# A change to a kernel

A Trainium2 kernel in Tile. Each change is traced through the code before it is run; then its result is given, and at the end why.

## The inputs

From the reference program:

~~~python
D_MODEL = 1024
BATCH = 1
SEQ = 256
DEPTH = 2
MEM_LEN = 256
CHUNK = 64
Q_BLOCK = 128
ROPE_THETA = 10000.0
EPS = 1e-6
NEG_BIG = -1e30
DIFF_HEADS = 8
DIFF_HD = 64
DIFF_VD = 2 * DIFF_HD
DIFF_W = DIFF_HEADS * DIFF_VD
LRU_W = D_MODEL
LRU_BLOCKS = 8
LRU_BW = LRU_W // LRU_BLOCKS
CONV_W = 4
RG_C = 8.0
XATTN_HEADS = 4
XATTN_HD = D_MODEL // XATTN_HEADS
XATTN_W = XATTN_HEADS * XATTN_HD
N_BRANCH = 3
D_FF = 4 * D_MODEL
IN_SPLITS = (
    2 * DIFF_HEADS * DIFF_HD,
    2 * DIFF_HEADS * DIFF_HD,
    DIFF_W,
    LRU_W,
    LRU_W,
    XATTN_W,
    N_BRANCH * D_MODEL,
)
N_IN = sum(IN_SPLITS)
DEPTH_2 = 1
HEAD_DIM = 64
N_SB = 4
N_MOBA = 4
N_FOX = 4
N_DSA = 4
BRANCH_W = 4 * HEAD_DIM
N_BRANCH_2 = 4
MOBA_BLOCK = 256
MOBA_TOPK = 3
MOBA_Q_CHUNK = 32
DSA_TOPK = 256
IDX_HEADS = 8
IDX_DIM = 32
T5_BUCKETS = 32
T5_MAX_DIST = 128
D_FF_2 = 2816
CONV_W_2 = 3
RMS_EPS = 1e-6
NEG_BIG_2 = -1e30
P_IN = int(sum(IN_SIZES))
_drawn_inputs = setup_inputs
def setup_inputs(seed=0):
    out = dict(first_inputs(seed))
    for name, value in second_inputs(seed + 1).items():
        if name != "x":
            out[name + "_2"] = value
    return out
def setup_inputs(seed=0):
    import zlib
    import numpy as np
    out = dict(_drawn_inputs(seed))
    spreads = {}
    factors = {'norm_mem': 5.793,
     'rg_ba': 5.621,
     'rg_bi': 2.695,
     'norm_mix_g_2': 6.228,
     'norm_ffn_g_2': 7.435,
     'norm_final_g_2': 8.051,
     'fox_b_f_2': 8.0,
     'conv_b_2': 28.933}
    for name, (base, spread) in spreads.items():
        noise = np.random.default_rng([zlib.crc32(name.encode()), seed]).standard_normal(out[name].shape)
        drawn = base * np.exp(spread * noise) if base else spread * noise
        out[name] = __import__('jax').numpy.asarray(drawn.astype(out[name].dtype))
    for name, factor in factors.items():
        out[name] = (out[name] * factor).astype(out[name].dtype)
    return out
~~~

## The kernel

This version passes the check below. Parts that the changes do not touch are left out, as marked.

~~~python
import math
import numpy as np
import concourse.bass as bass
import concourse.tile as tile
from concourse import mybir
F = mybir.dt.float32
FR = mybir.dt.float32r
BF = mybir.dt.bfloat16
AF = mybir.ActivationFunctionType
OP = mybir.AluOpType
AX = mybir.AxisListType
D = 1024
# ... lines 13 to 41 left out
NPAR = _param_layout()
# ... lines 43 to 76 left out
def arrays(**inp):
    g = {k: np.asarray(v) for k, v in inp.items()}
    a = {}
    par = np.zeros((128, NPAR), np.float32)
# ... lines 81 to 83 left out
    for l in range(DEPTH):
# ... lines 85 to 88 left out
        put("nme", l, _feat(g["norm_mem"][l]))
# ... lines 90 to 112 left out
    put("nm2", 0, _feat(g["norm_mix_g_2"][0]))
    put("nf2", 0, _feat(g["norm_ffn_g_2"][0]))
# ... lines 115 to 117 left out
    a["par"] = par
# ... lines 119 to 135 left out
    a["up2"] = np.ascontiguousarray(
# ... lines 137 to 145 left out
    a["memT"] = np.ascontiguousarray(g["mem"][0].T.reshape(8, 128, S).transpose(1, 0, 2))
    a.update(constants())
    return a
def plan():
# ... lines 150 to 174 left out
    out += [("up2", j) for j in range(NT2)]
# ... lines 176 to 178 left out
class Prog:
    AHEAD = 2
    STAGE = 3
    SEGS = 3
    GAP = 2
    def __init__(self, tc, A, out, pools, dbg=None):
        self.tc, self.nc, self.A, self.out, self.dbg = tc, tc.nc, A, out, dbg
        self.cp, self.wp, self.sp, self.kp, self.pp, self.dp = pools
        self.plan = plan()
        self.pos = self.dpos = self.spos = 0
        self.staged, self.split = {}, {}
        self.pend, self.light, self.heavy = [], [], []
# ... lines 191 to 196 stand in the diff
        return self.pp.tile([128, 512], F, tag="ps", name="ps")
    def small(self, n, name="sm"):
        return self.sp.tile([128, n], F, tag="sm", name=name)
    def pump(self, limit=None):
        nc = self.nc
        while self.spos < min(self.pos + self.AHEAD + 1, len(self.plan), limit or 1 << 30):
            while self.dpos < min(self.spos + self.STAGE, len(self.plan)):
                key, j = self.plan[self.dpos]
                n = self.A[key].shape[2]
                w = self.wp.tile([128, 2048], F, tag="ws", bufs=self.STAGE, name="ws")
# ... lines 207 to 212 stand in the diff
                    f()
            w, n = self.staged.pop(self.spos)
            hi = self.wp.tile([128, 2048], FR, tag="wh", bufs=self.AHEAD + 1, name="wh")
            lo = self.wp.tile([128, 2048], FR, tag="wl", bufs=self.AHEAD + 1, name="wl")
            e = n // 4 if self.spos < 4 else n
            for o in range(0, n, e):
                nc.scalar.activation(hi[:, o:o + e], w[:, o:o + e], AF.Copy)
                nc.vector.tensor_sub(lo[:, o:o + e], w[:, o:o + e], hi[:, o:o + e].bitcast(F))
            self.split[self.spos] = (hi, lo)
            self.spos += 1
    def take(self, key, j):
        assert self.plan[self.pos] == (key, j), (self.plan[self.pos], key, j)
        r = self.split.pop(self.pos)
        self.pos += 1
        return r
    def run_light(self):
        for g in list(self.light):
            if next(g, "end") == "end":
                self.light.remove(g)
    def spawn(self, g, prio=5, gap=None):
        self.heavy.append([prio, self.clock, g, gap or self.GAP])
        self.heavy.sort(key=lambda h: h[0])
# ... lines 235 to 248 left out
            e()
    def step(self, mm, ev=None, early=False):
        if early:
            self.pump()
        self.flush()
        self.run_light()
        self.run_heavy()
# ... lines 256 to 268 stand in the diff
        def g():
            while key not in ok:
                yield
            fn()
        self.light.append(g())
    def later(self, fn, n=1):
        def g():
            for _ in range(n):
                yield
            fn()
        self.light.append(g())
# ... lines 280 to 282 left out
        mm(out, lhsT=l[0], rhs=r[1], start=False, stop=False, skip_group_check=True)
        mm(out, lhsT=l[1], rhs=r[0], start=False, stop=stop, skip_group_check=True)
    def mm_w(self, bank, w, X, nk=8, p0=0, first=True, last=True, kstride=256, c0=0):
        for k in range(nk):
            p, i = divmod(k, 2)
            r = (X[0][p0 + p][:, i, :], X[1][p0 + p][:, i, :])
            for t in range(2):
# ... lines 290 to 295 stand in the diff
            r = (w[0][:, k * cols:(k + 1) * cols], w[1][:, k * cols:(k + 1) * cols])
            for t in range(2):
# ... lines 298 to 303 stand in the diff
        if scale is None:
            nc.scalar.activation(hi, src, AF.Copy)
            nc.vector.tensor_sub(lo, src, hi.bitcast(F))
        else:
            nc.scalar.activation(hi, src, AF.Copy, scale=scale)
            nc.vector.scalar_tensor_tensor(lo, src, scale, hi.bitcast(F), op0=OP.mult, op1=OP.subtract)
        return hi, lo
    def hilo_g(self, src, gcols):
        nc = self.nc
        hi, lo = self.t(FR, name="hi"), self.t(FR, name="lo")
        for i in range(2):
            nc.scalar.activation(hi[:, i, :], src[:, i, :], AF.Copy, scale=gcols[i])
        for i in range(2):
            nc.vector.scalar_tensor_tensor(lo[:, i, :], src[:, i, :], gcols[i], hi[:, i, :].bitcast(F),
                                           op0=OP.mult, op1=OP.subtract)
        return hi, lo
    def square(self, src):
        sq = self.t(name="sq")
        self.nc.scalar.activation(sq, src, AF.Square)
        return sq
    def par(self, nm, l, j):
        o, _ = PCOLS[nm, l]
        return self.P[:, o + j:o + j + 1]
    def sumsq(self, bank, sq, first, last):
        n = sq.shape[1]
        for i in range(n):
            for t in range(2):
                self.nc.tensor.matmul(bank[:, t:t + 1], lhsT=sq[:, i, t * 128:(t + 1) * 128], rhs=self.ones,
                                      start=first and i == 0 and t == 0, stop=last and i == n - 1,
                                      skip_group_check=True)
    def fold(self, a, b=None):
        if b is None:
# ... lines 336 to 338 left out
    def rstd(self, out, src, n, inv):
        v = self.small(n, name="v")
        self.nc.vector.tensor_scalar(v, src, inv, EPS, op0=OP.mult, op1=OP.add)
        self.nc.gpsimd.tensor_tensor(out, v, self.mhalf[:, :n], op=OP.pow)
    def spread(self, bank, rs, R):
        for t in range(2):
            self.nc.tensor.transpose(bank[:, 256 + t * 128:256 + (t + 1) * 128],
                                     rs[:, t:t + 1].to_broadcast([128, 128]), self.ident)
        self.nc.scalar.activation(R, bank[:, 256:], AF.Copy)
    def normtiles(self, name):
        rs = self.cp.tile([128, 2], F, tag="rs", bufs=4, name="rs" + name)
        R = self.cp.tile([128, 256], F, tag="R", bufs=4, name="R" + name)
        return rs, R
    def dump(self, name, t, rows=128):
        if self.dbg is not None and name in self.dbg:
# ... lines 354 to 359 stand in the diff
        cst = cp.tile([128, 960], F, name="cst")
        lamv = self.t(name="lamv").rearrange("p a b -> p (a b)")
        def load_mem(ps):
            for p in ps:
                nc.sync.dma_start(out=self.mem[p], in_=A["memT"][:, 2 * p:2 * p + 2, :])
        def load_x():
            nc.sync.dma_start(out=lamv, in_=bass.AP(tensor=A["lamv"].tensor, offset=A["lamv"].offset,
# ... lines 367 to 375 stand in the diff
        self.anti = cst[:, 128:256]
        self.rope = cst[:, 256:512].rearrange("p (t c) -> p t c", t=2)
        self.causal_f = cst[:, 512:640]
        self.ones = cp.tile([128, 1], F, name="ones")
        nc.vector.memset(self.ones, 1.0)
        self.mhalf = cp.tile([128, 16], F, name="mhalf")
        nc.vector.memset(self.mhalf, -0.5)
# ... lines 383 to 387 left out
        self.zeros = cp.tile([128, 256], F, name="zeros")
        nc.gpsimd.memset(self.zeros, 0.0)
    def setup2(self):
# ... lines 391 to 395 left out
        self.neglam = cp.tile([128, 2], F, name="neglam")
        self.sublng = cp.tile([128, 2], F, name="sublng")
        pr = self.t(name="pr").rearrange("p a b -> p (a b)")
        lv = lamv.rearrange("p (l j a) -> p l j a", l=2, j=4)
        dot = self.small(4)
        for l in range(2):
            for j in range(2):
                nc.vector.tensor_mul(pr[:, :64], lv[:, l, 2 * j, :], lv[:, l, 2 * j + 1, :])
                nc.vector.tensor_reduce(dot[:, 2 * l + j:2 * l + j + 1], pr[:, :64], axis=AX.X, op=OP.add)
        ex = self.small(4)
        nc.scalar.activation(ex, dot, AF.Exp)
        for l in range(2):
# ... lines 408 to 410 left out
            nc.vector.tensor_scalar(self.sublng[:, l:l + 1], self.par("sub", l, 0), 1.0 - li, None, op0=OP.mult)
        self.hb = cp.tile([128, 2, 40], F, name="hb")
        self.sp2 = cp.tile([128, 2, 8], F, name="sp2")
        self.sp4 = cp.tile([128, 2, 8], F, name="sp4")
        for l in range(2):
            o, _ = PCOLS["bg", l]
            nc.vector.tensor_scalar(self.hb[:, l, 0:24], self.P[:, o:o + 24], 0.5, None, op0=OP.mult)
            o, _ = PCOLS["rba", l]
            nc.vector.tensor_scalar(self.hb[:, l, 24:40], self.P[:, o:o + 16], 0.5, None, op0=OP.mult)
            o, _ = PCOLS["rla", l]
            lam = self.P[:, o:o + 8]
            sp = self.small(8)
# ... lines 423 to 435 left out
    def softplus_neg(self, out, lam, n):
        nc = self.nc
        a, e, w, z = (self.small(n) for _ in range(4))
        nc.scalar.activation(a, lam, AF.Abs)
        nc.scalar.activation(e, a, AF.Exp, scale=-1.0)
        self.log1p_exp(out, e, w, z)
        nc.vector.tensor_scalar(a, lam, -1.0, 0.0, op0=OP.mult, op1=OP.max)
        nc.vector.tensor_add(out, out, a)
    def mem_split(self, l):
        out = []
        for p in range(4):
            out.append(self.hilo_g(self.mem[p], [self.par("nme", l, 2 * p + i) for i in range(2)]))
            if p % 2 and self.spos < 2:
                self.pump(self.spos + 1)
        return tuple(zip(*out))
    def kvk(self, l, M, K):
        for j in range(4):
            bank = self.ps()
            def mm(j=j, bank=bank):
                self.mm_w(bank, self.take(f"kvk{l}", j), M)
            def ev(j=j, bank=bank):
                K[j] = self.t(name="Km")
                self.nc.vector.tensor_mul(K[j], bank.rearrange("p (a b) -> p a b", a=2),
                                          self.Rm[:, None, :].to_broadcast([128, 2, 256]))
            yield mm, lambda ev=ev: self.when(self.mok, "R", ev)
    def kvv(self, l, M, V):
        for c in range(2):
            banks = [self.ps(), self.ps()]
            for half in range(2):
                def mm(c=c, half=half, banks=banks):
                    self.mm_x(banks, self.take(f"kvv{l}", 2 * c + half), M, half)
                def ev(c=c, banks=banks):
                    for t in range(2):
                        V[c, t] = self.t(name="Vm", shape=(128, 512))
                        self.nc.scalar.activation(V[c, t], banks[t], AF.Copy, scale=self.rsm[:, t:t + 1])
                yield mm, ((lambda ev=ev: self.when(self.mok, "rs", ev)) if half else None)
    def rope_ev(self, bank, t, rs, dst):
        nc = self.nc
        z = bank.rearrange("p (g h c) -> p g h c", g=8, h=2)
        cosb = self.rope[:, t, None, 0:64].to_broadcast([128, 8, 64])
        o = self.t(name="rz", shape=(128, 512))
        ov = o.rearrange("p (g h c) -> p g h c", g=8, h=2)
        r = rs[:, t:t + 1]
        m = self.t(name="rm", shape=(128, 512))
# ... lines 480 to 482 left out
        for h in range(2):
            sb = self.rope[:, t, None, 64 + 32 * h:96 + 32 * h].to_broadcast([128, 8, 32])
            nc.vector.scalar_tensor_tensor(mv[:, :, h, :], z[:, :, 1 - h, :], r, sb, op0=OP.mult, op1=OP.mult)
        nc.vector.tensor_add(o, o, m)
        def tr():
            pt = self.ps()
            for j in range(4):
                nc.tensor.transpose(pt[:, j * 128:(j + 1) * 128], o[:, j * 128:(j + 1) * 128], self.ident)
            for j in range(2):
                nc.scalar.activation(dst[j][:, :, t * 128:(t + 1) * 128],
                                     pt[:, j * 256:(j + 1) * 256].rearrange("p (a b) -> p a b", a=2), AF.Copy)
        self.later(tr, 2)
    def attn_pair(self, l, p, Q, K, V, Y):
# ... lines 496 to 498 left out
        mx, nb, ls, r = (self.sp.tile([128, 8], F, tag="at", bufs=24, name="at") for _ in range(4))
        ee, PT = {}, {}
        yb = [None]
        def scores(h):
            c0 = 4 * h
            for c in range(2):
                s = self.ps()
# ... lines 506 to 512 left out
                e = self.t(name="e", shape=(128, 512))
                for t in range(2):
                    o, n = 128 * t, 128 * (t + 1)
                    j = c0 + 2 * c + t
                    nc.vector.tensor_reduce(mx[:, j:j + 1], s[:, o:o + n], axis=AX.X, op=OP.max)
# ... lines 518 to 536 left out
        def transp(h):
            a = ee[h, 0]
            pt = self.ps()
            for j in range(3):
                nc.tensor.transpose(pt[:, j * 128:(j + 1) * 128], a[:, j * 128:(j + 1) * 128], self.ident)
            PT[h] = self.t(name="PT", shape=(128, 512))
            nc.scalar.activation(PT[h][:, :384], pt[:, :384], AF.Copy)
        def pv(h):
            if h == 0:
                yb[0] = self.ps()
# ... lines 547 to 566 left out
        sq = self.t(name="ysq", shape=(128, 512))
# ... lines 568 to 579 left out
    def mem_head(self, h, q, K, V, Y):
# ... lines 581 to 598 left out
        pt = self.ps()
# ... lines 600 to 604 left out
        nc.scalar.activation(PT, pt.rearrange("p (a b) -> p a b", a=2), AF.Copy)
        yield
        o = self.ps()
# ... lines 608 to 612 left out
        Y[h] = self.hilo(o.rearrange("p (a b) -> p a b", a=2))
    def lru_ev(self, l, p, bank, st):
# ... lines 615 to 617 left out
        for i in range(2):
            n = 2 * p + i
            nc.scalar.activation(xc[:, i, :], z[:, i, :], AF.Identity, scale=self.par("cw", l, 24 + n),
                                 bias=self.par("cb", l, n))
        for j in range(1, 4):
            for i in range(2):
                n = 2 * p + i
                nc.vector.scalar_tensor_tensor(xc[:, i, j:], z[:, i, :256 - j], self.par("cw", l, (3 - j) * 8 + n),
# ... lines 626 to 628 left out
    def lru_gates(self, l, p, st):
        nc = self.nc
        xc = st["xc", p]
        br, bi = self.ps(), self.ps()
# ... lines 633 to 639 left out
        for i in range(2):
            n = 2 * p + i
            c = slice(i * 256, (i + 1) * 256)
            nc.scalar.activation(ti[:, i, :], bi[:, c], AF.Tanh, scale=0.5, bias=self.hb[:, l, 32 + n:33 + n])
            nc.scalar.activation(s[:, i, :], br[:, c], AF.Tanh, scale=0.5, bias=self.hb[:, l, 24 + n:25 + n])
            nc.scalar.activation(a0[:, i, :], s[:, i, :], AF.Exp, scale=self.sp4[:, l, n:n + 1],
                                 bias=self.sp4[:, l, n:n + 1])
            nc.scalar.activation(s[:, i, :], s[:, i, :], AF.Tanh, scale=self.sp2[:, l, n:n + 1],
# ... lines 648 to 660 left out
    def lru_root(self, l, st):
# ... lines 662 to 664 left out
        for p in range(4):
# ... lines 666 to 671 left out
            st["Y"][p] = self.hilo(u)
    def gelu_ev(self, p, bank, st):
# ... lines 674 to 680 left out
        nc.scalar.activation(w, w, AF.Tanh, scale=math.sqrt(2.0 / math.pi))
        nc.vector.scalar_tensor_tensor(w, w, 1.0, z, op0=OP.add, op1=OP.mult)
        st["gy", p] = w
    def wstep(self, key, j, X, ev, early=False, **kw):
        bank = self.ps()
        self.step(lambda: self.mm_w(bank, self.take(key, j), X, **kw), (lambda: ev(bank)) if ev else None, early)
    def wpair(self, key, j, X, ev, early=False):
        banks = [self.ps(), self.ps()]
        def mm():
            w = [self.take(key, j), self.take(key, j + 1)]
            for p in range(4):
                for bank, ww in zip(banks, w):
                    for i in range(2):
                        k = 2 * p + i
                        r = (X[0][p][:, i, :], X[1][p][:, i, :])
                        for t in range(2):
# ... lines 697 to 702 stand in the diff
        self.step(mm, evs, early)
    def post_chunk(self, j, bank, post, box):
        b = bank.rearrange("p (a b) -> p a b", a=2)
        sq = self.square(b)
        if j < 3:
            y = box["y", j] = self.t(name="yg")
            for i in range(2):
                self.nc.scalar.activation(y[:, i, :], b[:, i, :], AF.Copy, scale=self.par(*post, 2 * j + i))
        else:
            box["y", j] = b
        self.sum_chunk(j, sq, box)
    def sum_chunk(self, j, sq, box):
        if j == 0:
            box["sq"] = sq
        elif j < 3:
            self.fold(box["sq"], sq)
            if j == 2:
                self.fold(box["sq"])
        else:
            def acc():
                bank = box["bank"] = self.ps()
                self.sumsq(bank, box["sq"][:, 0:1, :], True, False)
                self.sumsq(bank, sq, False, True)
                rs = self.cp.tile([128, 2], F, tag="rs", bufs=4, name="rsp")
                v = self.small(2, name="v")
                self.nc.vector.tensor_scalar(v, bank[:, :2], 1.0 / D, None, op0=OP.mult)
                if "q2" in box:
                    self.nc.vector.tensor_mul(v, v, box["q4"])
                self.nc.vector.tensor_scalar(v, v, EPS, None, op0=OP.add)
                self.nc.gpsimd.tensor_tensor(rs, v, self.mhalf[:, :2], op=OP.pow)
# ... lines 733 to 739 stand in the diff
        return R
    def post_norm(self, box, post, pre, nxt):
        nc = self.nc
        while "rs" not in box:
            yield
        R = self.spread_box(box)
        def grow(p, r):
            y, x, hi = box["y", p], self.X[p], nxt["hi"][p]
            if p < 3:
                t, c = y, slice(*r)
                nc.vector.tensor_mul(t[:, c, :], y[:, c, :],
                                     R[:, None, :].to_broadcast([128, r[1] - r[0], 256]))
            else:
                t, c = self.t(name="yt"), slice(*r)
                for i in range(*r):
                    nc.vector.scalar_tensor_tensor(t[:, i, :], y[:, i, :], self.par(*post, 2 * p + i), R,
                                                   op0=OP.mult, op1=OP.mult)
            nc.vector.tensor_add(x[:, c, :], x[:, c, :], t[:, c, :])
            for i in range(*r):
                nc.scalar.activation(hi[:, i, :], x[:, i, :], AF.Copy, scale=self.par(*pre, 2 * p + i))
        def low(p, r):
            for i in range(*r):
                nc.vector.scalar_tensor_tensor(nxt["lo"][p][:, i, :], self.X[p][:, i, :], self.par(*pre, 2 * p + i),
                                               nxt["hi"][p][:, i, :].bitcast(F), op0=OP.mult, op1=OP.subtract)
        for p in range(4):
            nxt["hi"].append(self.t(FR, name="hi"))
            nxt["lo"].append(self.t(FR, name="lo"))
        todo = [(0, (0, 1)), (0, (1, 2)), (1, (0, 2)), (2, (0, 2)), (3, (0, 2))]
        for n, (p, r) in enumerate(todo):
            grow(p, r)
            if n:
# ... lines 771 to 777 stand in the diff
            box.extend(sqs())
            for p in range(1, 4):
                self.fold(box[0], box[p])
            self.fold(box[0])
        self.tails.append(squares)
        yield
        yield
        bank = self.ps()
        def tail():
            self.sumsq(bank, box[0][:, 0:1, :], True, True)
            self.rstd(rs, bank[:, :2], 2, 1.0 / D)
            ok["rs"] = True
        self.tails.append(tail)
        yield
        if R is None:
            return
        def tail2():
            self.spread(bank, rs, R)
            ok["R"] = True
# ... lines 797 to 813 stand in the diff
        HH = ([], [])
        ok = {}
        self.light.append(self.norm_x(X["sq"], rs, R, ("nmp", l, HH), ok))
        XX = (X["hi"], X["lo"])
        Q, K, V = {}, {}, {}
        YA, YM, YL = {}, {}, {}
        st = {"n": 0, "Y": YL}
        for g in range(2):
            for hf in range(2):
                st["w", g, hf] = self.t(name="rgw", shape=(128, 512))
                nc.sync.dma_start(out=st["w", g, hf], in_=self.A[f"rgw{l}"][:, g, hf * 512:(hf + 1) * 512])
        for c in range(2):
            for w in range(3):
                banks = [self.ps(), self.ps()]
                for half in range(2):
                    def mm(c=c, w=w, half=half, banks=banks):
                        self.mm_x(banks, self.take(f"inq{l}", (2 * w + c) * 2 + half), XX, half)
                    def ev(c=c, w=w, banks=banks):
                        if w < 2:
                            dst = [self.t(name="qk"), self.t(name="qk")]
                            (Q, K)[w][2 * c], (Q, K)[w][2 * c + 1] = dst
                            for t in range(2):
                                self.rope_ev(banks[t], t, rs, dst)
                        else:
                            for t in range(2):
                                V[c, t] = self.t(name="V", shape=(128, 512))
                                nc.scalar.activation(V[c, t], banks[t], AF.Copy, scale=rs[:, t:t + 1])
                            for p in (2 * c, 2 * c + 1):
                                self.spawn(self.attn_pair(l, p, Q, K, V, YA), 4)
                    self.step(mm, (lambda ev=ev: self.when(ok, "rs", ev)) if half else None)
        XX = HH
        def qm_ev(j):
            def ev(bank):
                q = self.t(name="qm")
                nc.scalar.activation(q, bank.rearrange("p (a b) -> p a b", a=2), AF.Copy)
                self.spawn(self.mem_head(j, q, KM, VM, YM), 3)
            return ev
        for j in range(4):
            self.wstep(f"inw{l}", 8 + j, XX, qm_ev(j))
        for j in range(4):
            self.wstep(f"inw{l}", j, XX, lambda bank, j=j: self.lru_ev(l, j, bank, st))
        for j in range(4):
            self.wstep(f"inw{l}", 4 + j, XX, lambda bank, j=j: self.light.append(self.gelu_ev(j, bank, st)))
        if l == 1:
            self.spawn(self.t5_tables(), 9)
        acc, MH, ML = {}, {}, {}
        for b, key, Y in ((2, "pm", YM), (1, "pl", YL), (0, "pa", YA)):
            tg = {}
            def gate_ev(j, tg=tg, b=b):
                def ev(bank):
                    gz = self.t(name="gz")
                    for i in range(2):
                        n = 8 * b + 2 * j + i
                        nc.scalar.activation(gz[:, i, :], bank[:, i * 256:(i + 1) * 256], AF.Tanh, scale=0.5,
# ... lines 868 to 870 left out
            def merge_ev(j, tg=tg, b=b):
                def ev(bank):
                    bv = bank.rearrange("p (a b) -> p a b", a=2)
                    nc.vector.scalar_tensor_tensor(tg[j], tg[j], 1.0, bv, op0=OP.add, op1=OP.mult)
                    if b == 2:
                        acc[j] = tg[j]
                    else:
                        nc.vector.tensor_add(acc[j], acc[j], tg[j])
                    if b == 0:
                        MH[j], ML[j] = self.hilo(acc[j], scale=0.5)
                return ev
            for j in range(4):
                self.wstep(f"inw{l}", 12 + 4 * b + j, XX, gate_ev(j))
            self.need(Y)
            YY = ([Y[p][0] for p in range(4)], [Y[p][1] for p in range(4)])
            for j in range(4):
                self.wstep(f"{key}{l}", j, YY, merge_ev(j))
# ... lines 888 to 892 left out
        self.wpair(f"wo{l}", 0, MM, wo_ev)
        for j in range(2, 4):
            self.wstep(f"wo{l}", j, MM, wo_ev(j), True)
        nxt = {"hi": [], "lo": []}
        self.light.append(self.post_norm(box, ("nmo", l), ("nlp", l), nxt))
# ... lines 898 to 903 left out
        XX = (nxt["hi"], nxt["lo"])
        rs2 = self.cp.tile([128, 2], F, tag="rs", bufs=4, name="rs2")
        self.light.append(self.norm_x(nxt["sq"], rs2))
        AH, AL = {}, {}
        def up_ev(j):
            def ev(bank):
# ... lines 910 to 913 left out
                AH[j], AL[j] = self.hilo(rl)
            return ev
        self.wpair(f"up{l}", 0, XX, up_ev)
# ... lines 917 to 946 left out
    def t5_tables(self):
# ... lines 948 to 956 left out
        ps = self.ps()
# ... lines 958 to 962 left out
        for p in range(4):
# ... lines 964 to 968 left out
            ps = self.ps()
# ... lines 970 to 1016 left out
    def attn_out(self, st, h, PT, v):
# ... lines 1018 to 1021 left out
        if st["n"] == 4:
            st["Y"].append(self.hilo(st["o"].rearrange("p (a b) -> p a b", a=2)))
    def sb_head(self, h, Q, K, V, st):
        nc = self.nc
        s = self.ps()
        self.qk_scores(s, Q, K, h)
        self.diag(s, self.strictb)
        th, pr, E = (self.t(name="sb", shape=(128, 512)) for _ in range(3))
        nc.scalar.activation(th[:, :384], s[:, :384], AF.Tanh, scale=0.0625)
# ... lines 1031 to 1041 left out
    def fox_head(self, h, Q, K, V, c, st):
        nc = self.nc
        s = self.ps()
# ... lines 1045 to 1049 left out
        e = self.t(name="fe", shape=(128, 512))
# ... lines 1051 to 1057 left out
    def t5_head(self, h, Q, K, V, g0, add, st):
        nc = self.nc
        s = self.ps()
        if add is None:
# ... lines 1062 to 1068 left out
        e = self.t(name="te", shape=(128, 512))
# ... lines 1070 to 1078 left out
    def dsa_index(self, xq, xk, w, box):
        nc = self.nc
        acc = self.t(name="isc", shape=(128, 512))
        nc.gpsimd.memset(acc[:, 128:256], 0.0)
        nc.vector.tensor_copy(acc[:, 0:128], self.causal_f)
        nc.vector.tensor_copy(acc[:, 256:384], self.causal_f)
        for h in range(8):
            s = self.ps()
# ... lines 1087 to 1091 left out
            rl = self.t(name="rl2", shape=(128, 512))
            nc.scalar.activation(rl[:, :384], s[:, :384], AF.Relu)
            for t, o, n in self.SEG:
                nc.vector.scalar_tensor_tensor(acc[:, o:o + n], rl[:, o:o + n], w[t][:, h:h + 1], acc[:, o:o + n],
# ... lines 1096 to 1098 left out
        m8 = [self.sp.tile([128, 8], F, tag="at", bufs=24, name="m8") for _ in range(2)]
        for rnd in range(8):
            for t, o, n in self.SEG:
                nc.vector.max(out=m8[t], in_=acc[:, o:o + n])
            for t, o, n in self.SEG:
                nc.vector.match_replace(out=acc[:, o:o + n], in_to_replace=m8[t], in_values=acc[:, o:o + n],
# ... lines 1105 to 1107 left out
        add = self.t(BF, name="add", shape=(128, 512))
        nc.vector.tensor_scalar(add[:, :384], acc[:, :384], REPL, NEG, op0=OP.not_equal, op1=OP.mult)
        box["add"] = add
    def fox_cum(self, ff, c):
        nc = self.nc
        ps = self.ps()
        for t in range(2):
            nc.tensor.transpose(ps[0:4, t * 128:(t + 1) * 128], ff[t], self.ident)
        f, a, e, w, z = (self.t(name="fx", shape=(128, 512))[0:4, 0:256] for _ in range(5))
        nc.vector.tensor_scalar(f, ps[0:4, 0:256], self.foxb[0:4, 0:1], None, op0=OP.add)
        nc.scalar.activation(a, f, AF.Abs)
        nc.scalar.activation(e, a, AF.Exp, scale=-1.0)
        yield
        self.log1p_exp(a, e, w, z)
        yield
        nc.vector.scalar_tensor_tensor(a, f, 0.0, a, op0=OP.min, op1=OP.subtract)
        nc.vector.tensor_tensor_scan(c[0:4, :], a, self.zeros[0:4, :], 0.0, op0=OP.add, op1=OP.add)
    def block2(self, X):
        nc = self.nc
# ... lines 1127 to 1133 stand in the diff
        nc.sync.dma_start(out=sel, in_=self.A["cst2"][:, 768:1280])
        self.sel = sel
        self.foxb = self.cp.tile([4, 1], F, name="foxb")
        nc.sync.dma_start(out=self.foxb, in_=self.A["foxb"])
        FT, box = {}, {}
        YB = {i: [] for i in range(4)}
        BR = {i: {"Y": YB[i]} for i in range(4)}
        names = ["ixq", "kk", "dsq", "mbq", "mbk", "fxq", "fxk", "sbq", "sbk"]
        def f_ev(j):
            def ev(bank):
# ... lines 1144 to 1146 left out
                else:
                    nc.scalar.activation(o, bank.rearrange("p (a b) -> p a b", a=2), AF.Copy)
# ... lines 1149 to 1165 left out
        def tok(key, V, cols):
            banks = [self.ps(), self.ps()]
            for half in range(2):
                def ev():
                    for t in range(2):
                        V[t] = self.t(name="V2", shape=(128, 512))
                        nc.scalar.activation(V[t][:, :cols], banks[t][:, :cols], AF.Copy, scale=rs[:, t:t + 1])
                    if key == "in2b":
                        box["c"] = self.t(name="cum", shape=(128, 512))[:, 0:256]
                        self.spawn(self.fox_cum([VB[t][:, 320:324] for t in range(2)], box["c"]), 1)
                self.step(lambda: self.mm_x(banks, self.take(key, half), XX, half, cols),
                          (lambda: self.when(ok, "rs", ev)) if half else None)
        tok("in2b", VB, 332)
        for j in range(3):
            self.wstep("in2f", j, XX, lambda bank, j=j: self.when(ok, "R", lambda: f_ev(j)(bank)))
        tok("in2a", VA, 512)
        XX = HN
        for j in range(3, 9):
            self.wstep("in2f", j, XX, f_ev(j))
        tg = {}
        def gate_ev(i, j):
            def ev(bank):
                gz = self.t(name="g2")
                nc.scalar.activation(gz, bank.rearrange("p (a b) -> p a b", a=2), AF.Tanh, scale=0.5)
# ... lines 1190 to 1192 left out
        for i in (1, 2, 0, 3):
            for j in range(4):
# ... lines 1195 to 1200 left out
                self.wstep("g2", 4 * i + j, XX, gate_ev(i, j))
        assert ds_started
        acc, MH, ML = {}, {}, {}
        for n, i in enumerate((1, 2, 0, 3)):
            self.need(YB[i], 1)
            yh, yl = YB[i][0]
            banks = [self.ps() for _ in range(4)]
            def mm(i=i, banks=banks):
                w = self.take("br", i)
                for j in range(4):
                    self.mm_w(banks[j], w, ([yh], [yl]), nk=2, kstride=1024, c0=256 * j)
            def ev(i=i, n=n, banks=banks):
                for j in range(4):
# ... lines 1214 to 1216 left out
                    if n == 0:
                        acc[j] = g
                    else:
                        nc.vector.tensor_add(acc[j], acc[j], g)
                    if n == 3:
                        MH[j], ML[j] = self.hilo(acc[j], scale=0.5)
# ... lines 1223 to 1225 left out
        bk = {}
        GH, GL, HH, HL = [], [], [], []
        def add_x(j, bank, split):
            nc.vector.tensor_add(self.X[j], self.X[j], bank.rearrange("p (a b) -> p a b", a=2))
            self.sum_chunk(j, self.square(self.X[j]), bk)
            if split:
                hi, lo = self.hilo_g(self.X[j], [self.par("nf2", 0, 2 * j + i) for i in range(2)])
                GH.append(hi)
                GL.append(lo)
        self.wpair("wo2", 0, MM, lambda j: lambda bank: add_x(j, bank, True))
        for j in range(2, 4):
# ... lines 1237 to 1265 stand in the diff
                for i in range(2):
                    n = i * NT2 + j
                    nc.scalar.activation(a[:, i, :], b[:, i, :], AF.Identity, scale=self.par("cw2", 0, 88 + n),
                                         bias=self.par("cb2", 0, n))
                for d in (1, 2):
                    for i in range(2):
                        n = i * NT2 + j
                        nc.vector.scalar_tensor_tensor(a[:, i, d:], b[:, i, :256 - d],
                                                       self.par("cw2", 0, 44 * (2 - d) + n), a[:, i, d:],
                                                       op0=OP.mult, op1=OP.add)
                self.light.append(ffn_rest(j, a))
        def ffn_rest(j, a):
            yield
            p, i = divmod(j, 2)
            if i == 0:
                AH[p], AL[p] = self.t(FR, name="ah"), self.t(FR, name="al")
                pair[p] = self.t(name="vv")
            v = pair[p]
            nc.scalar.activation(a[:, 0, :], a[:, 0, :], AF.Gelu)
            nc.vector.tensor_mul(v[:, i, :], a[:, 0, :], a[:, 1, :])
            if i:
# ... lines 1287 to 1295 stand in the diff
        for c in range(4):
            bank = self.ps()
            for kc in range(3):
                key, idx, nk = (("dn2a", 2 * c + kc, 8), ("dn2b", c, 6))[kc == 2]
                self.step(lambda: self.mm_w(bank, self.take(key, idx), XX, nk=nk, p0=4 * kc, first=kc == 0,
                                            last=kc == 2),
                          (lambda bank=bank, c=c: add_x(c, bank, False)) if kc == 2 else None)
        self.settle()
        R = self.spread_box(bk)
        for p in range(4):
            for i in range(2):
                nc.vector.scalar_tensor_tensor(self.X[p][:, i, :], self.X[p][:, i, :], self.par("nfin", 0, 2 * p + i),
                                               R, op0=OP.mult, op1=OP.mult)
            nc.sync.dma_start(out=self.out[:, 2 * p:2 * p + 2, :], in_=self.X[p])
    def run(self):
        nc = self.nc
        self.setup()
        M = self.mem_split(0)
        self.rsm, self.Rm = (self.cp.tile([128, n], F, name=f"rm{n}") for n in (2, 256))
        self.mok = {}
        self.light.append(self.norm_x(lambda: [self.square(self.mem[p]) for p in range(4)], self.rsm, self.Rm,
# ... lines 1317 to 1323 stand in the diff
                X["hi"].append(hi)
                X["lo"].append(lo)
        self.later(prep, 4)
        for mm, ev in self.kvv(0, M, V0):
            self.step(mm, ev)
        for mm, ev in self.kvk(0, M, K0):
            self.step(mm, ev)
        X, K1, V1 = self.layer(0, X, K0, V0, ("nmp", 1))
        X, _, _ = self.layer(1, X, K1, V1, ("nm2", 0))
        self.block2(X)
def program(tc, A, out, dbg=None):
    with tc.tile_pool(name="cp", bufs=1) as cp, tc.tile_pool(name="wp", bufs=1) as wp, \
            tc.tile_pool(name="sp", bufs=12) as sp, tc.tile_pool(name="kp", bufs=58) as kp, \
            tc.tile_pool(name="pp", bufs=8, space=bass.MemoryType.PSUM) as pp, \
            tc.tile_pool(name="dp", bufs=1, space=bass.MemoryType.DRAM) as dp, tc.manual_schedule():
        Prog(tc, A, out, (cp, wp, sp, kp, pp, dp), dbg).run()
def kernel(**inputs):
# ... lines 1341 to 1343 left out
    feed, A = {}, {}
    for name, a in arrays(**inputs).items():
        a = np.ascontiguousarray(a)
        feed[f"in_{name}_dram"] = a
        A[name] = nc.dram_tensor(f"in_{name}_dram", a.shape, mybir.dt.from_np(a.dtype), kind="ExternalInput").ap()
    out = nc.dram_tensor("out_0_dram", (128, 8, S), F, kind="ExternalOutput").ap()
    with tile.TileContext(nc) as tc:
        program(tc, A, out)
# ... lines 1352 to 1354 left out
~~~

## The check

Each version is built for the chip and then run in the instruction-level simulator with its race detector on. The run must end, and the outputs must be finite and agree with the reference within bounds. A version can fail by a data race, a semaphore race, a deadlock, NaN or inf, wrong values, a read of memory that it has not written, or a refusal by the build. The simulator fills memory that was never written with NaN and refuses most reads of bytes that still belong to an earlier tile. Tile gives a tile its slot at its first write; tiles of one tag take their slots in the order in which the code first writes them, while other ready work may be reordered; a deadlock over slots is found when the kernel is built. The race detector takes semaphore waits and drains, with what follows from them, as order. Queue order serves between TensorE's matmuls and transposes, except in the row-tile case below; on another engine it does not order a compute instruction's write after an earlier compute instruction's read, whatever the distance. It also counts as data races, when nothing orders them, two engines on one PSUM bank and 32-partition quadrant, reads included; two matmuls from different row tiles of one tiling mode into one bank and quadrant; and two Pool instructions in which different Q7 cores both read or both write the same 16 partitions, the cores being counted from each operand's start partition. A wait on an engine's compute instruction covers its earlier compute instructions. Most reads of SBUF or PSUM bytes last written under another tensor's name are refused, padding included.

## Change 1, to the kernel above

~~~diff
--- before.py
+++ after.py
@@ -191,6 +191,7 @@
         self.clock = 0
         self.after_dma = {}
         self.tails = []
+        self.midq = []
     def t(self, dt=F, shape=(128, 2, 256), name="k2"):
         return self.kp.tile(list(shape), dt, tag="k2", name=name)
     def ps(self):
@@ -207,6 +208,8 @@
                 for o in range(0, n, n // 4 if self.dpos == 0 else n):
                     e = n // 4 if self.dpos == 0 else n
                     nc.sync.dma_start(out=w[:, o:o + e], in_=self.A[key][j, :, o:o + e])
+                    if self.dpos == 0 and o == e:
+                        self.load_mem((1,))
                 self.staged[self.dpos] = (w, n)
                 self.dpos += 1
                 for f in self.after_dma.pop(self.dpos, []):
@@ -256,13 +259,18 @@
         self.clock += 1
         self.pump()
         mm()
+        self.mid(2.0)
         if ev is not None:
             self.pend.append(ev)
         p, self.tails = self.tails, []
         for f in p:
             f()
+    def mid(self, part):
+        while self.midq and self.midq[0][0] <= part:
+            self.midq.pop(0)[1]()
     def settle(self):
         self.flush()
+        self.mid(2.0)
         while self.light:
             self.run_light()
     def when(self, ok, key, fn):
@@ -290,6 +298,7 @@
                 o = k * kstride + c0 + t * 128
                 self.mm3(bank[:, t * 256:(t + 1) * 256], (w[0][:, o:o + 128], w[1][:, o:o + 128]), r,
                          first and k == 0 and t == 0, last and k == nk - 1)
+            self.mid((k + 1) / nk)
     def mm_x(self, banks, w, X, half, cols=512):
         for k in range(4):
             p, i = divmod(4 * half + k, 2)
@@ -298,6 +307,7 @@
                 c = slice(t * 128, (t + 1) * 128)
                 self.mm3(banks[t][:, :cols], (X[0][p][:, i, c], X[1][p][:, i, c]), r,
                          half == 0 and k == 0, half == 1 and k == 3)
+            self.mid((k + 1) / 4)
     def hilo(self, src, scale=None, width=None, neg_ok=True):
         nc = self.nc
         hi, lo = self.t(FR, name="hi"), self.t(FR, name="lo")
@@ -354,6 +364,9 @@
             self.nc.scalar.dma_start(out=self.dbg[name], in_=t)
     def setup(self):
         nc, A, cp = self.nc, self.A, self.cp
+        warm = self.small(1, name="warm")
+        nc.vector.memset(warm, 0.0)
+        nc.scalar.activation(warm, warm, AF.Tanh)
         self.mem = [self.t(name="mem") for _ in range(4)]
         self.X = [self.t(name="x") for _ in range(4)]
         self.P = cp.tile([128, NPAR], F, name="P")
@@ -367,9 +380,10 @@
                                                     ap=[[0, 128], [1, 512]]))
             for p in range(4):
                 nc.sync.dma_start(out=self.X[p], in_=A["xT"][:, 2 * p:2 * p + 2, :])
-        nc.scalar.dma_start(out=self.P, in_=A["par"])
-        load_mem((0, 1))
+        nc.sync.dma_start(out=self.P, in_=A["par"])
+        load_mem((0,))
         self.after_dma[1] = [lambda: load_mem((2, 3))]
+        self.load_mem = load_mem
         self.after_dma[2] = [lambda: nc.sync.dma_start(out=cst, in_=A["cst"])]
         self.after_dma[4] = [load_x]
         self.ident = cst[:, 0:128]
@@ -697,6 +711,7 @@
                             o = k * 256 + t * 128
                             self.mm3(bank[:, t * 256:(t + 1) * 256], (ww[0][:, o:o + 128], ww[1][:, o:o + 128]), r,
                                      k == 0 and t == 0, k == 7)
+                self.mid((p + 1) / 4)
         def evs():
             for i in range(2):
                 ev(j + i)(banks[i])
@@ -733,7 +748,7 @@
                 if "q2" in box:
                     self.nc.gpsimd.tensor_tensor(rs, rs, box["q2"], op=OP.mult)
                 box["rs"] = rs
-            self.later(acc)
+            self.midq.append((0.3, acc))
     def spread_box(self, box):
         R = self.cp.tile([128, 256], F, tag="R", bufs=4, name="Rp")
         self.spread(box["bank"], box["rs"], R)
@@ -771,7 +786,7 @@
                 low(*todo[n - 1])
         low(*todo[-1])
         nxt["sq"] = lambda: [self.square(self.X[p]) for p in range(4)]
-    def norm_x(self, sqs, rs, R=None, make=None, ok=None):
+    def norm_x(self, sqs, rs, R=None, make=None, ok=None, per=((0,), (), (1,), (), (2,), (), (3,))):
         box = []
         ok = {} if ok is None else ok
         def squares():
@@ -797,17 +812,28 @@
         self.tails.append(tail2)
         if make is not None:
             gn, l, HH = make
-            for p in range(4):
+            for ps in per:
                 yield
-                self.make_h(p, gn, l, R, HH)
-    def make_h(self, p, gn, l, R, HH):
-        h = self.t(name="h")
-        for i in range(2):
-            self.nc.vector.scalar_tensor_tensor(h[:, i, :], self.X[p][:, i, :], self.par(gn, l, 2 * p + i), R,
-                                                op0=OP.mult, op1=OP.mult)
-        hi, lo = self.hilo(h)
-        HH[0].append(hi)
-        HH[1].append(lo)
+                self.tails.append(lambda ps=ps: self.make_h(ps, gn, l, R, HH))
+    def make_h(self, ps, gn, l, R, HH):
+        nc = self.nc
+        prev = None
+        def low(h, hi):
+            lo = self.t(FR, name="lo")
+            nc.vector.tensor_sub(lo, h, hi.bitcast(F))
+            HH[1].append(lo)
+        for p in ps:
+            h, hi = self.t(name="h"), self.t(FR, name="hi")
+            for i in range(2):
+                nc.vector.scalar_tensor_tensor(h[:, i, :], self.X[p][:, i, :], self.par(gn, l, 2 * p + i), R,
+                                               op0=OP.mult, op1=OP.mult)
+            nc.scalar.activation(hi, h, AF.Copy)
+            HH[0].append(hi)
+            if prev is not None:
+                low(*prev)
+            prev = (h, hi)
+        if prev is not None:
+            low(*prev)
     def layer(self, l, X, KM, VM, nxt_gain):
         nc = self.nc
         rs, R = self.normtiles("x")
@@ -1127,7 +1153,7 @@
         rs, R = self.normtiles("x")
         HN = ([], [])
         ok = {}
-        self.light.append(self.norm_x(X["sq"], rs, R, ("nm2", 0, HN), ok))
+        self.light.append(self.norm_x(X["sq"], rs, R, ("nm2", 0, HN), ok, ((0, 1), (2, 3))))
         XX = (X["hi"], X["lo"])
         Rb = R[:, None, :].to_broadcast([128, 2, 256])
         sel = self.t(name="sel", shape=(128, 512))
@@ -1237,29 +1263,19 @@
             self.wstep("wo2", j, MM, lambda bank, j=j: add_x(j, bank, True), True)
         self.flush()
         def ffn_norm():
-            while "rs" not in bk:
-                yield
-            yield
             bk["R"] = self.spread_box(bk)
-            for p in (0, 2):
-                self.tails.append(lambda: [self.make_h(p + i, "nf2", 0, bk["R"], (HH, HL)) for i in range(2)])
-                yield
-        self.light.append(ffn_norm())
+            self.tails.append(lambda: self.make_h(range(4), "nf2", 0, bk["R"], (HH, HL)))
         AH, AL, pair = {}, {}, {}
         def ffn_ev(j, norm=False):
             def ev(bank):
                 if norm:
-                    self.light.append(ffn_late(j, bank))
+                    z = self.t(name="fz")
+                    nc.vector.tensor_mul(z, bank.rearrange("p (a b) -> p a b", a=2),
+                                         bk["R"][:, None, :].to_broadcast([128, 2, 256]))
+                    ffn_first(j, z)
                 else:
                     ffn_first(j, bank.rearrange("p (a b) -> p a b", a=2))
             return ev
-        def ffn_late(j, bank):
-            while "R" not in bk:
-                yield
-            z = self.t(name="fz")
-            nc.vector.tensor_mul(z, bank.rearrange("p (a b) -> p a b", a=2),
-                                 bk["R"][:, None, :].to_broadcast([128, 2, 256]))
-            ffn_first(j, z)
         def ffn_first(j, b):
             if True:
                 a = self.t(name="ca")
@@ -1287,9 +1303,10 @@
                 yield
                 nc.scalar.activation(AH[p], v, AF.Copy)
                 nc.vector.tensor_sub(AL[p], v, AH[p].bitcast(F))
-        self.wpair("up2", 0, (GH, GL), lambda j: ffn_ev(j, True))
+        self.midq.append((0.7, ffn_norm))
+        self.wpair("up2", 0, (GH, GL), lambda j: ffn_ev(j, True), True)
         for j in range(2, NT2):
-            self.wstep("up2", j, (HH, HL) if j > 5 else (GH, GL), ffn_ev(j, j <= 5))
+            self.wstep("up2", j, (HH, HL), ffn_ev(j), True)
         self.flush()
         XX = (AH, AL)
         bk = {}
@@ -1317,7 +1334,7 @@
                                       ok=self.mok))
         K0, V0 = {}, {}
         X = {"hi": [], "lo": [], "sq": lambda: [self.square(self.X[p]) for p in range(4)]}
-        self.later(self.setup2, 2)
+        self.later(self.setup2, 6)
         def prep():
             for p in range(4):
                 hi, lo = self.hilo_g(self.X[p], [self.par("nmp", 0, 2 * p + i) for i in range(2)])
~~~

### Trace

1. The hunks in order.
- `midq` list added.
- `pump`: on the second quarter DMA of weight 0, `self.load_mem((1,))` is called (tile `mem[1]`, tag `k2`).
- `step`, `settle`: `mid(2.0)`. `mm_w`, `mm_x`, `wpair`: `mid` after each k or p.
- `setup`: a `warm` tile (tag `sm`, [128,1]), memset and Tanh; `P` moves to the sync queue; `load_mem((0, 1))` becomes `load_mem((0,))`; `load_mem` is kept on self.
- `sum_chunk`: `acc` goes to `midq` at 0.3 (one `ps` bank).
- `norm_x`, `make_h`: groups `per`, run through `tails`.
- `block2`: groups `((0, 1), (2, 3))`; `ffn_norm` at 0.7; `up2` steps from j=2 all read `(HH, HL)`.
- `run`: `setup2` delayed from 2 to 6.

2. `mid`, one trip. In `wpair`, p=0 gives part 0.25, below 0.3. p=1 gives 0.5, so an `acc` at the head runs. p=2 gives 0.75, so an `ffn_norm` at 0.7 runs. In `mm_w` with nk=8, k=2 gives 0.375. Can `acc` spoil the open accumulation of the host bank? It writes its own `self.ps()` tile, and `first_mm` clears bits only in the 2 KiB bank it writes, as the Trainium skill's PSUM page states. Two live tiles of tag `ps` hold different banks, so the open group keeps its bits.

3. Does `bk["R"]` exist when `up2` uses it? `self.flush()` before it runs the pending chunk 3 `add_x`, assuming the unprinted body of `flush` empties `pend`, so `midq` holds `acc`. `self.midq.append((0.7, ffn_norm))` comes second. In the `wpair` call, `acc` runs after p=1 and sets `box["rs"]`; `ffn_norm` runs after p=2 and sets `bk["R"]`, then appends `make_h(range(4), ...)` to `tails`. At the end of that step the tails run and fill `HH` and `HL` with four tiles each. The pair's evictions run at the next step's flush, when R is set; j=2 then finds HH full. `acc` and `ffn_norm` run before `bk = {}` rebinds the name.

4. Final norm: `settle` does `flush`, `mid(2.0)`, so `acc` has run before `R = self.spread_box(bk)` reads `bk["rs"]`.

5. `norm_x` in a layer. run_light 1 appends squares, 3 the `tail`, 4 `tail2`, 5 make_h((0,)), 7 (1,), 9 (2,), 11 (3,); 6, 8 and 10 append empty groups, where `prev` stays None. There are 2·3·2 = 12 `inq` steps, and `XX = HH` is first read in step 13. In `block2` make_h runs at 5 and 6, and HN is first read at step 8 (2+3+2 steps before). `ps=ps` binds each group. `prev` hands each h, hi pair to `low` once: p=0 after p=1's h, and the last after the loop. Order in HH[0] and HH[1] stays 0,1,2,3.

6. `warm`: `nc.vector.memset(warm, 0.0)` precedes the Tanh in place on ScalarE; both are in SBUF and legal. One more `sm` tile of width 1 is released at once, and nothing later reads it.

7. `setup2` at run_light 7: the first phase has 4 `kvv` and 4 `kvk` steps, so it runs within them; `neglam`, `hb` and `sp4` are first read in `layer`. `lamv` and `cst` DMAs are issued in `pump` before dpos passes 4, long before.

8. The moved write of `mem[1]`: who writes it before the first read? The old `setup` wrote it with `load_mem((0, 1))`. The new one writes only `mem[0]`; the sole writer of `mem[1]` is `self.load_mem((1,))`, inside `pump`, at `self.dpos == 0 and o == e`. So the first `pump` must come before the first read.

9. The order by hand. `run` does `self.setup()`, then `M = self.mem_split(0)`. In it, p=0: `self.hilo_g(self.mem[0], ...)`; `p % 2` is 0, so no pump. p=1: the statement `out.append(self.hilo_g(self.mem[p], ...))` comes first and reads `mem[1]` by ScalarE (`AF.Copy`, scale `gcols[i]`) and by VectorE (`scalar_tensor_tensor`). Only afterwards does `if p % 2 and self.spos < 2: self.pump(self.spos + 1)` run with limit 1. There dpos=0, n//4 = e; o=0 issues quarter 0, o=e issues quarter 1, then the DMA into `mem[1]`. The write is coded after both reads.

10. Does Tile turn that round? Dependencies follow coded order, so the DMA becomes a write after a read, not the source of the read. `mem[1]` has had no write when it is read and holds no slot yet. For p=2 and p=3 the same pump's `after_dma[1]` issues `load_mem((2, 3))` when dpos becomes 1, before those reads, so they close.

11. Could an earlier pump close it? The printed lines of `setup` hold none; lines 383 to 387 are left out and could hold one. The printed order (old `mem[0]`, `mem[1]` in `setup`, then w0, then `mem[2]`, `mem[3]` from `after_dma[1]`, in time for p=2) fits a first pump at p=1. On the printed lines nothing writes `mem[1]` first.

12. `P` on the sync queue: its DMA is issued in `setup` before every `par` read, and Tile puts its semaphore wait there, whichever queue it is on.

13. Weighing. The `midq`, `tails` and `up2` reorderings hold by the counts above. The one fault is the read of `mem[1]` in `mem_split(0)` ahead of its only DMA, the same on every schedule and among the first instructions. The forecast is a read of memory never written; a refusal at build for the same reason is the near alternative, and a pump in the unprinted lines of `setup` would make it pass.

Verdict before the run: it reads memory that it has not written, or goes out of bounds (chance of passing: 32 in 100).

### Result

The version read memory that it had not written, or went out of bounds.

~~~text
RuntimeError: Attempt to read data for sbuf tensor mem_78 (id: 8) accessed memory that's uninitialized
~~~

## Trying a fix

Step 9 found this fault. The name mem in mem_78 fits a `self.mem` tile, by that step `mem[1]`; 78 and id 8 are the build's own numbers. The repair tried here is to code a pump before the p=1 read, keeping the DMA between weight 0's quarters.

~~~diff
--- before.py
+++ after.py
@@ -459,7 +459,7 @@
         out = []
         for p in range(4):
-            out.append(self.hilo_g(self.mem[p], [self.par("nme", l, 2 * p + i) for i in range(2)]))
             if p % 2 and self.spos < 2:
                 self.pump(self.spos + 1)
+            out.append(self.hilo_g(self.mem[p], [self.par("nme", l, 2 * p + i) for i in range(2)]))
         return tuple(zip(*out))
     def kvk(self, l, M, K):
~~~

At p=1 the pump now issues all four `mem` loads not yet issued, so the reads of `mem[1]`, `mem[2]` and `mem[3]` follow their writes. At p=3 the pump still reaches weight 1. The pumps and tiles keep their counts; only the splits of the weights and of `mem[1]` and `mem[3]` change places. The failing version already built, which speaks against a slot deadlock. A race or wrong value in the reordered norms, hidden so far, is the main risk. Chance of passing: 84 in 100.

The patched version passed the check.

The run confirms that coding the pump before the read cures the fault; the patched version was not run on a chip. The forecast's "all four `mem` loads not yet issued" is false: `setup` issues `mem[0]`, so the pump issues three. The patch keeps the change's load between weight 0's quarters, but puts the first pump, with its DMAs and the split of weight 0, ahead of the split of `mem[1]`, and the second pump, with its DMAs and the split of weight 1, ahead of the split of `mem[3]`. The forecast's "only the splits" left out those DMAs. The norm and `midq` hunks passed together; none was tested alone.

## Why change 1 failed

The deciding rule is the check's: memory never written may as a rule not be read, and dependencies follow coded order, so a later DMA cannot feed an earlier read. Before the change `setup` itself loaded `mem[1]`, ahead of `mem_split`.

A chip would be harmed too (not run): `hilo_g` would split whatever bytes lay there into `M`, which feeds `kvv` and `kvk`.

The trace in hindsight. The forecast of the trace was right. Steps 8 and 9 decided it, and they hold. Step 11 rested on left-out lines of `setup`; the result bears out that none of them loads `mem[1]` first. Step 13's alternative, a refusal at build, did not occur. Steps 3 and 4 rested on the unprinted body of `flush`; the failing run stopped without testing them, while the patched version, which keeps those hunks, passed as a whole.

To carry over. When a change moves a load out of setup into a lazily called routine, find the first call that issues the load and check that it stands in the code before the first read of the tile.
